# A change to a kernel

A Trainium2 kernel in Tile for eight cores. Each change is traced through the code before it is run; then its result is given, and at the end why.

## The inputs

From the reference program:

~~~python
D_MODEL = 1024
BATCH = 1
SEQ = 512
DEPTH = 2
GRID_W = 64
CTX_LEN = 256
EPS = 1e-6
N_MOD = 9
D_FF = 2816
D_CONV = 512
CONV_W = 3
MLA_HEADS = 8
MLA_NOPE = 64
MLA_ROPE = 32
MLA_V = 64
MLA_Q_RANK = 256
MLA_KV_RANK = 128
MLA_SCALE = (MLA_NOPE + MLA_ROPE) ** -0.5
ROPE_BASE = 10000.0
Q_BLOCK = 128
EVEN_Q_START = 3 * D_CONV
EVEN_KV_START = EVEN_Q_START + MLA_Q_RANK
D_EVEN_IN = EVEN_KV_START + MLA_KV_RANK + MLA_ROPE
D_EVEN_OUT = D_CONV + MLA_HEADS * MLA_V
HGRN_HEADS = 8
HGRN_EXPAND = 128
D_HGRN = HGRN_HEADS * HGRN_EXPAND
HGRN_SCALE = HGRN_EXPAND ** -0.5
HGRN_CHUNK = 64
D_ODD_IN = 5 * D_HGRN
N_EVEN = (DEPTH + 1) // 2
N_ODD = DEPTH // 2
kernel_name = "hybrid_conv_mla_hgrn2_macaron_dit"
_drawn_inputs = setup_float32
def setup_float32(seed: int = 0) -> dict:
    key = jax.random.key(0)
    ks = jax.random.split(key, 22)
    def nrm(k, shape, scale=1.0):
        return jax.random.normal(k, shape, jnp.float32) * scale
    def w(k, shape, fan_in, scale=1.0):
        return nrm(k, shape, scale * fan_in ** -0.5)
    def gain(k, shape):
        return 1.0 + nrm(k, shape, 0.02)
    return {
        "x": nrm(ks[0], (BATCH, SEQ, D_MODEL)),
        "c": nrm(ks[1], (BATCH, D_MODEL)),
        "ctx": nrm(ks[2], (BATCH, CTX_LEN, D_MODEL)),
        "c_ctx": nrm(ks[3], (D_MODEL,)),
        "ada_w": w(ks[4], (DEPTH, D_MODEL, N_MOD * D_MODEL), D_MODEL, 0.5),
        "ada_b": nrm(ks[5], (DEPTH, N_MOD * D_MODEL), 0.02),
        "norm_g": gain(ks[6], (DEPTH, 3, D_MODEL)),
        "ffn_w1": w(ks[7], (DEPTH, 2, D_MODEL, D_FF), D_MODEL),
        "ffn_w3": w(ks[8], (DEPTH, 2, D_MODEL, D_FF), D_MODEL),
        "ffn_w2": w(ks[9], (DEPTH, 2, D_FF, D_MODEL), D_FF),
        "even_w_in": w(ks[10], (N_EVEN, D_MODEL, D_EVEN_IN), D_MODEL),
        "even_conv_w": w(ks[11], (N_EVEN, CONV_W, D_CONV), CONV_W),
        "mla_q_norm_g": gain(ks[12], (N_EVEN, MLA_Q_RANK)),
        "mla_w_uq": w(ks[13], (N_EVEN, MLA_Q_RANK, MLA_HEADS * (MLA_NOPE + MLA_ROPE)), MLA_Q_RANK),
        "mla_kv_norm_g": gain(ks[14], (N_EVEN, MLA_KV_RANK)),
        "mla_w_ukv": w(ks[15], (N_EVEN, MLA_KV_RANK, MLA_HEADS * (MLA_NOPE + MLA_V)), MLA_KV_RANK),
        "even_w_out": w(ks[16], (N_EVEN, D_EVEN_OUT, D_MODEL), D_EVEN_OUT),
        "odd_w_in": w(ks[17], (N_ODD, D_MODEL, D_ODD_IN), D_MODEL),
        "hgrn_lb_logits": nrm(ks[18], (DEPTH, 2, D_HGRN), 0.1),
        "hgrn_g_norm_g": gain(ks[19], (N_ODD, HGRN_EXPAND)),
        "odd_w_out": w(ks[20], (N_ODD, D_HGRN, D_MODEL), D_HGRN),
        "final_norm_g": gain(ks[21], (D_MODEL,)),
    }
def setup_float32(seed=0):
    import zlib
    import numpy as np
    out = dict(_drawn_inputs(seed))
    spreads = {}
    factors = {'ctx': 4.694,
     'norm_g': 3.933,
     'mla_q_norm_g': 23.147,
     'mla_kv_norm_g': 24.458,
     'hgrn_lb_logits': 3.88,
     'hgrn_g_norm_g': 54.945,
     'final_norm_g': 7.603}
    for name, (base, spread) in spreads.items():
        noise = np.random.default_rng([zlib.crc32(name.encode()), seed]).standard_normal(out[name].shape)
        drawn = base * np.exp(spread * noise) if base else spread * noise
        out[name] = __import__('jax').numpy.asarray(drawn.astype(out[name].dtype))
    for name, factor in factors.items():
        out[name] = (out[name] * factor).astype(out[name].dtype)
    return out
def setup_inputs():
    return {k: jnp.asarray(v).astype(jnp.bfloat16) for k, v in setup_float32(0).items()}
~~~

## The kernel

This version passes the check below. Parts that the changes do not touch are left out, as marked.

~~~python
import numpy as np
import ml_dtypes
import concourse.bass as bass
from concourse import mybir
dt = mybir.dt
ALU = mybir.AluOpType
AF = mybir.ActivationFunctionType
AX = mybir.AxisListType
F32, F16, BF, FR, I32 = dt.float32, dt.float16, dt.bfloat16, dt.float32r, dt.int32
GROUPS = [list(range(8))]
EPS = 1e-6
MLA_SCALE = 96 ** -0.5
HG_SCALE = 128 ** -0.5
def input_shard_spec():
    C = ("core_a", "core_b", "hbm")
    return {
        "ffn_w1": (None, None, None, C),
        "ffn_w3": (None, None, None, C),
        "ffn_w2": (None, None, C, None),
        "even_conv_w": (None, None, C),
        "mla_w_uq": (None, None, C),
        "mla_w_ukv": (None, None, C),
        "odd_w_out": (None, C, None),
        "hgrn_lb_logits": (None, None, C),
    }
def _rope():
    inv = (10000.0 ** (-np.arange(8, dtype=np.float32) / 8)).astype(np.float32)
    tok = np.arange(512)
    ang = np.stack([(tok // 64)[:, None] * inv, (tok % 64)[:, None] * inv], 1).astype(np.float32)
    c = np.repeat(np.cos(ang)[:, :, None, :], 2, 2).reshape(512, 32)
    s = np.repeat(np.sin(ang)[:, :, None, :], 2, 2).reshape(512, 32)
    q = np.zeros((64, 768), np.float32)
    q[0:32, 0:512] = c.T
    q[32:64, 0:512] = s.T
    q[0:32, 512:] = 1.0
    return q
def _masks():
    s = np.arange(128)[:, None]
    t = np.arange(128)[None]
    same = (s // 64) == (t // 64)
    return np.stack([same & (s <= t), same & (s >= t)], 1).astype(np.uint16)
def kernel(tc, ins, outs):
    nc = tc.nc
    V, A, T, SP = nc.vector, nc.scalar, nc.tensor, nc.sync
    pid = SP.partition_id()
# ... lines 46 to 48 left out
    idh_d = nc.inline_tensor(eye.astype(np.float16), name="idh_d")
    idb_d = nc.inline_tensor(eye.astype(ml_dtypes.bfloat16), name="idb_d")
    CH = 100000
    with tc.sbuf_pool(name="cst", bufs=1) as C, tc.sbuf_pool(name="wt", bufs=1) as W, \
            tc.sbuf_pool(name="act", bufs=1) as P, tc.sbuf_pool(name="wk", bufs=2) as K, \
            tc.psum_pool(name="pm", bufs=1) as PM:
        def ps_mm(tag="mm"):
            return PM.tile([128, 512], F32, name=tag, tag=tag, bufs=2 if tag == "mm" else 3)
        def ps_st(shape, d=F32):
            return PM.tile(shape, d, name="st", tag="st", bufs=3)
        def ps_ys():
            return PM.tile([128, 8, 32], F32, name="ys", tag="st", bufs=3)
        def mx(shape, d=F32):
            return PM.tile(shape, d, name="mx", tag="mx", bufs=3)
        last = [None]
        def mm(*a, **k):
            last[0] = T.matmul(*a, **k)
            return last[0]
        def dep(later, earlier):
            tc.add_manual_dep(later.ins, earlier.ins.name,
                              mybir.DependencyInfo(mybir.DependencyClass.Sync, mybir.DependencyReason.DATA), reason="pace")
        def ld(out, in_):
            d = SP.dma_start(out=out, in_=in_)
            if last[0] is not None:
                dep(d, last[0])
            return d
        Q = []
        def tick(n=1):
            for _ in range(n):
                if Q:
                    Q.pop(0)()
        def gather(dst, src, pat, stream, kind="repeat"):
            with tc.collective(replica_groups=GROUPS, shared_outs=[dst], sems=1, stream=stream) as cc:
                inc = cc.remote_dma_broadcast_einops(dst, src, remote_sem=cc.sems[0], **{kind: pat})
                cc.wait_inc(cc.sems[0], inc, acquire=[dst])
        cc_ = C.tile([128, 2, 8], BF, name="cc_")
        A.dma_start(out=cc_[:, 0, :], in_=ins["c"][0, :].rearrange("(p k) -> p k", k=8))
        A.dma_start(out=cc_[:, 1, :], in_=ins["c_ctx"].rearrange("(p k) -> p k", k=8))
        idb = C.tile([128, 128], BF, name="idb")
        A.dma_start(out=idb[:], in_=idb_d[:, :])
        ada0a = W.tile([128, 8, 256], BF, name="ada0a")
        SP.dma_start(out=ada0a[:], in_=ins["ada_w"][0, :, bass.ds(pid * 256, 256)].rearrange("(p k) n -> p k n", k=8))
        xrow = P.tile([96, 1024], BF, name="xrow", tag="xrow")
        SP.dma_start(out=xrow[64:96], in_=ins["ctx"][0, bass.ds(pid * 32, 32), :])
        for g in range(2):
            SP.dma_start(out=xrow[g * 32:(g + 1) * 32], in_=ins["x"][0, bass.ds(pid * 32 + g * 256, 32), :])
        rows = C.tile([128, 128], BF, name="rows")
        V.memset(rows[:], 0.0)
        A.dma_start(out=rows[0:48], in_=ins["norm_g"].rearrange("l j (k p) -> (l j k) p", p=128))
        A.dma_start(out=rows[48:56], in_=ins["final_norm_g"].rearrange("(k p) -> k p", p=128))
        A.dma_start(out=rows[56:58], in_=ins["mla_q_norm_g"].rearrange("o (k p) -> (o k) p", p=128))
        A.dma_start(out=rows[58:59], in_=ins["mla_kv_norm_g"][:, :])
        A.dma_start(out=rows[59:60], in_=ins["hgrn_g_norm_g"][:, :])
        SP.dma_start(out=rows[60:62], in_=ins["ada_b"][0, bass.ds(pid * 256, 256)].rearrange("(m p) -> m p", p=128))
        SP.dma_start(out=rows[62:69], in_=ins["ada_b"][0, bass.ds(pid * 896 + 2048, 896)].rearrange("(m p) -> m p", p=128))
        SP.dma_start(out=rows[69:78], in_=ins["ada_b"][1, bass.ds(pid * 1152, 1152)].rearrange("(m p) -> m p", p=128))
        A.dma_start(out=rows[78:82], in_=ins["hgrn_lb_logits"].rearrange("l d p -> (l d) p"))
        A.dma_start(out=rows[82:85, 0:64], in_=ins["even_conv_w"][0])
        idh = C.tile([128, 128], F16, name="idh")
        A.dma_start(out=idh[:], in_=idh_d[:, :])
        qtab = C.tile([128, 768], F32, name="qtab")
        mask = C.tile([128, 2, 2, 128], dt.uint16, name="mask")
        w13, w2 = {}, {}
        def ffn_pieces(l, j):
            w13[l, j] = W.tile([128, 2, 8, 352], BF, name=f"w13_{l}{j}", tag="w13", bufs=2)
            w2[l, j] = W.tile([128, 3, 1024], BF, name=f"w2_{l}{j}", tag="w2", bufs=2)
            a, b = w13[l, j], w2[l, j]
            f2 = ins["ffn_w2"][l, j]
            return [lambda: ld(a[:, 0], ins["ffn_w1"][l, j].rearrange("(k p) f -> p k f", p=128)),
                    lambda: ld(a[:, 1], ins["ffn_w3"][l, j].rearrange("(k p) f -> p k f", p=128)),
                    lambda: (ld(b[:, 0:2], f2[0:256].rearrange("(k p) f -> p k f", p=128)),
                             ld(b[0:96, 2], f2[256:352]))]
        ffn_tiles = {}
        f00 = ffn_pieces(0, 0)
        f00[0]()
        f00[1]()
        adab = W.tile([128, 8, 896], BF, name="ada0b", tag="ada")
        ewin = ins["even_w_in"][0]
        win0 = W.tile([128, 8, 672], BF, name="win0", tag="win")
        wc, wcv = win0[:, :, 0:416], win0[:, :, 416:672]
        wuq = W.tile([128, 2, 96], BF, name="wuq")
        wukv = W.tile([128, 128], BF, name="wukv")
        wo = [W.tile([128, 1024], BF, name=f"wo{l}") for l in range(2)]
        ada1 = {}
        wod = {}
        def ada0b_piece(i):
            ld(adab[:, 2 * i:2 * i + 2], ins["ada_w"][0].rearrange("(p k) n -> p k n", k=8)[:, 2 * i:2 * i + 2, bass.ds(pid * 896 + 2048, 896)])
        def ada1_piece(i):
            if not ada1:
                ada1[0] = W.tile([128, 8, 1152], BF, name="ada1", tag="ada")
            ld(ada1[0][:, 2 * i:2 * i + 2], ins["ada_w"][1].rearrange("(p k) n -> p k n", k=8)[:, 2 * i:2 * i + 2, bass.ds(pid * 1152, 1152)])
        def conv_piece(i, o):
            ld(wcv[:, :, i * 64:(i + 1) * 64], ewin[:, bass.ds(pid * 64 + o, 64)].rearrange("(k p) f -> p k f", p=128))
        def small_piece():
            ld(wuq[:], ins["mla_w_uq"][0].rearrange("(k p) f -> p k f", p=128))
            ld(wukv[:], ins["mla_w_ukv"][0])
            ld(qtab[64:128], qtab_d[:, :])
            for h in range(2):
                ld(wo[0][h * 64:(h + 1) * 64], ins["even_w_out"][0, bass.ds(pid * 64 + h * 512, 64), :])
        def wod_piece(i):
            if not wod:
                wod[0] = W.tile([128, 8, 5, 128], BF, name="wod", tag="win")
            ld(wod[0][:, :, i, :], ins["odd_w_in"][0][:, bass.ds(pid * 128 + i * 1024, 128)].rearrange("(k p) f -> p k f", p=128))
        def small2_piece():
            for j in range(2):
                ld(mask[:, :, j, :], mask_d[:, :, :])
            ld(wo[1][:], ins["odd_w_out"][0])
        ones = {}
        for n in (1024, 256, 128):
            ones[n] = C.tile([128, 128], FR, name=f"ones{n}")
            V.memset(ones[n][:].bitcast(F32), 1.0 / n)
        one1 = C.tile([1, 128], FR, name="one1")
        V.memset(one1[:].bitcast(F32), 1.0)
        epsr = C.tile([1, 256], FR, name="epsr")
        V.memset(epsr[:].bitcast(F32), EPS)
        cs = C.tile([128, 2, 8], F32, name="cs")
        A.activation(cs[:], cc_[:], AF.Tanh, scale=0.5)
        V.scalar_tensor_tensor(cs[:], cs[:], 1.0, cc_[:], ALU.add, ALU.mult)
        V.tensor_scalar(cs[:], cs[:], 0.5, None, ALU.mult)
        sc = C.tile([128, 8, 4], F16, name="sc")
        V.tensor_copy(sc[:, :, 0:2], cs[:].rearrange("p v k -> p k v"))
        V.tensor_tensor(sc[:, :, 2:4], cs[:].rearrange("p v k -> p k v"), sc[:, :, 0:2], ALU.subtract)
        X = [P.tile([128, 8, 32], F32, name=f"X{g}") for g in range(3)]
        xps = mx([128, 8, 96], BF)
        for k in range(8):
            T.transpose(xps[:, k, :], xrow[:, k * 128:(k + 1) * 128], idb[0:96, 0:96])
        for g in (2, 0, 1):
            V.tensor_copy(X[g][:], xps[:, :, g * 32:(g + 1) * 32])
        vps = ps_st([128, 128], BF)
        T.transpose(vps[:], rows[:], idb[:])
        vec = C.tile([128, 128], F32, name="vec")
        V.tensor_copy(vec[:], vps[:])
        ng = vec[:, 0:48].rearrange("p (l j k) -> p l j k", l=2, j=3)
        MOD = {}
        for l in range(2):
            MOD[l] = [C.tile([128, 3, 2, 8], F32, name=f"{n}{l}") for n in ("am", "bm", "gm")]
        def ada_mods(l, m0, n, wt, brow):
            ps = ps_st([128, n, 4])
            for m in range(n):
                for k in range(8):
                    mm(ps[:, m, :], lhsT=wt[:, k, m * 128:(m + 1) * 128], rhs=sc[:, k, :], start=k == 0, stop=k == 7)
            lo = C.tile([128, n, 2], F32, name=f"alo{l}{m0}")
            A.copy(lo[:], ps[:, :, 2:4])
            V.tensor_tensor(lo[:], lo[:], vec[:, brow:brow + n].unsqueeze(2).to_broadcast([128, n, 2]), ALU.add)
            snd = C.tile([128, n, 2], F32, name=f"asnd{l}{m0}")
            V.tensor_tensor(snd[:], ps[:, :, 0:2], lo[:], ALU.add)
            allm = C.tile([128, 8, 2 * n], F32, name=f"mods{l}{m0}")
            gather(allm[:], snd[:].rearrange("p m v -> p (m v)"), "R p f -> S p R f", "m")
            mv = allm[:].rearrange("p r (i v) -> p (r i) v", v=2).rearrange("p (m k) v -> p m v k", k=8)
            am, bm, gm = MOD[l]
            def sel(c):
                js = [j for j in range(3) if m0 <= 3 * j + c < m0 + n]
                if not js:
                    return None, None
                f = 3 * js[0] + c - m0
                return slice(js[0], js[-1] + 1), mv[:, f:f + 3 * len(js) - 2:3]
            j, s = sel(1)
            for v in range(2):
                V.scalar_tensor_tensor(am[:, j, v], s[:, :, v], 1.0, ng[:, l, j, :], ALU.add, ALU.mult)
            j, s = sel(0)
            for v in range(2):
                V.tensor_copy(bm[:, j, v], s[:, :, v])
            j, s = sel(2)
            if s is not None:
                for v in range(2):
                    V.tensor_scalar(gm[:, 0:3:2, v], s[:, 0:3:2, v], 0.5, None, ALU.mult)
                V.tensor_copy(gm[:, 1], s[:, 1])
        def rsqrt(ms, n):
            y = K.tile([128, 64], F32, name="ry")
            V.tensor_scalar(y[:, 0:n].bitcast(I32), ms.bitcast(I32), -0.5, float(0x5F3759DF), ALU.mult, ALU.add)
            t = K.tile([128, 64], F32, name="rt")
            for _ in range(2):
                V.tensor_tensor(t[:, 0:n], y[:, 0:n], y[:, 0:n], ALU.mult)
                V.scalar_tensor_tensor(t[:, 0:n], t[:, 0:n], -0.5, ms, ALU.mult, ALU.mult)
                V.scalar_tensor_tensor(y[:, 0:n], t[:, 0:n], 1.5, y[:, 0:n], ALU.add, ALU.mult)
            return y
        def b_t(ap, n=32):
            return ap.unsqueeze(2).to_broadcast([128, 8, n])
        def rms(g, gain, out, bias=None):
            sq = K.tile([128, 8, 32], FR, name="sq")
            A.activation(sq[:], X[g][:], AF.Square)
            xa = K.tile([128, 8, 32], F32, name="xa")
            V.tensor_tensor(xa[:], X[g][:], b_t(gain), ALU.mult)
            st = ps_st([128, 32])
            for k in range(8):
                mm(st[:], lhsT=ones[1024][:], rhs=sq[:, k, :], start=k == 0, stop=False)
            mm(st[:], lhsT=one1[:], rhs=epsr[:, 0:32], start=False, stop=True)
            rs = rsqrt(st[:], 32)
            rb = rs[:, 0:32].unsqueeze(1).to_broadcast([128, 8, 32])
            if bias is None:
                V.tensor_tensor(out, xa[:], rb, ALU.mult)
            else:
                V.tensor_tensor(xa[:], xa[:], rb, ALU.mult)
                V.tensor_tensor(out, xa[:], b_t(bias), ALU.add)
        UO = [P.tile([128, 8, 32], F16, name=f"UO{g}") for g in range(3)]
        UA = [P.tile([128, 8, 8, 32], F16, name=f"UA{g}") for g in range(3)]
        RCV = [P.tile([128, 8, 256], F16, name=f"RCV{g}") for g in range(3)]
        PART = [P.tile([128, 8, 8, 32], F16, name=f"PART{g}") for g in range(3)]
        def norm_gather(g, l, j):
            with tc.high_priority(offset=CH):
                am, bm, _ = MOD[l]
                v = 1 if g == 2 else 0
                rms(g, am[:, j, v, :], UO[g][:], bm[:, j, v, :])
                gather(UA[g][:].rearrange("p r k t -> p r (k t)"), UO[g][:].rearrange("p k t -> p (k t)"),
                       "R p f -> S p R f", f"g{g}")
        def scatter(g, terms, tag):
            n = len(terms)
            for d2 in range(4):
                pt = ps_mm(tag)
                for jj in range(2):
                    d = 2 * d2 + jj
                    for m, (lh, rh) in enumerate(terms):
                        mm(pt[:, jj * 256:(jj + 1) * 256], lhsT=lh[:, d * 128:(d + 1) * 128], rhs=rh, start=m == 0, stop=m == n - 1)
                o = PART[g][:, :, 2 * d2:2 * d2 + 2, :].rearrange("p s k t -> p k s t")
                i = pt[:].rearrange("p (k s t) -> p k s t", k=2, s=8)
                if d2 % 2 == 0:
                    A.copy(o, i)
                else:
                    V.tensor_copy(o, i)
                tick()
            gather(RCV[g][:], PART[g][:].rearrange("p s k t -> p s (k t)"), "R p S f -> S p R f", f"g{g}", "rearrange")
        def fin(g, l, j):
            with tc.high_priority(offset=CH):
                ys = ps_ys()
                for r in range(8):
                    mm(ys[:].rearrange("p k t -> p (k t)"), lhsT=idh[:], rhs=RCV[g][:, r, :], start=r == 0, stop=r == 7)
                t = K.tile([128, 8, 32], F32, name="nt")
                V.tensor_tensor(t[:], ys[:], b_t(MOD[l][2][:, j, 1 if g == 2 else 0, :]), ALU.mult)
                V.tensor_tensor(X[g][:], X[g][:], t[:], ALU.add)
        def gemm(g, l, j, tag="mm", tanh=False, first=None):
            w_a, w_b = w13[l, j], w2[l, j]
            h = K.tile([128, 3, 256], F16, name="h" + tag)
            for m in range(3):
                M = 128 if m < 2 else 96
                pt = ps_mm(tag)
                for w in range(2):
                    for k in range(8):
                        mm(pt[0:M, w * 256:(w + 1) * 256], lhsT=w_a[:, w, k, m * 128:m * 128 + M],
                           rhs=UA[g][:, :, k, :], start=k == 0, stop=k == 7)
                        if first and m == w == k == 0:
                            first()
                s = K.tile([128, 256], F32, name="s" + tag)
                if tanh:
                    A.activation(s[0:M], pt[0:M, 0:256], AF.Tanh, scale=0.5)
                    V.scalar_tensor_tensor(s[0:M], s[0:M], 1.0, pt[0:M, 0:256], ALU.add, ALU.mult)
                    V.scalar_tensor_tensor(h[0:M, m, :], s[0:M], 0.5, pt[0:M, 256:512], ALU.mult, ALU.mult)
                else:
                    A.activation(s[0:M], pt[0:M, 0:256], AF.Silu)
                    V.tensor_tensor(h[0:M, m, :], s[0:M], pt[0:M, 256:512], ALU.mult)
                tick()
            scatter(g, [(w_b[0:(128, 128, 96)[m], m], h[0:(128, 128, 96)[m], m, :]) for m in range(3)], tag)
        wq = W.tile([128, 2, 128], FR, name="wq")
        wkv = W.tile([128, 128], FR, name="wkv")
        def mix0_weights():
            V.tensor_copy(wcv[:, :, 192:224], wc[:, :, 384:416])
            for i in range(2):
                V.tensor_scalar(wq[:, i, 0:96], wuq[:, i], vec[:, 56 + i:57 + i], None, ALU.mult)
            for a in range(2):
                o = 16 * a
                V.tensor_scalar(wcv[:, :, 224 + o:232 + o], wc[:, :, 392 + o:400 + o], -1.0, None, ALU.mult)
                V.tensor_copy(wcv[:, :, 232 + o:240 + o], wc[:, :, 384 + o:392 + o])
                V.tensor_scalar(wq[:, :, 96 + o:104 + o], wq[:, :, 72 + o:80 + o], -1.0, None, ALU.mult)
                V.tensor_copy(wq[:, :, 104 + o:112 + o], wq[:, :, 64 + o:72 + o])
            V.tensor_scalar(wkv[:], wukv[:], vec[:, 58:59], None, ALU.mult)
        CA = [P.tile([128, 8, 96], FR, name=f"CA{g}", tag=f"CA{g}") for g in range(3)]
        KT = P.tile([128, 768], FR, name="KT", tag="KT")
        QT = [P.tile([96, 256], FR, name=f"QT{g}") for g in range(3)]
        VV = P.tile([128, 6, 64], F16, name="VV")
        AB = [P.tile([128, 256], F16, name=f"AB{g}") for g in range(3)]
        gv = P.tile([64, 514 + 258], F32, name="gv", tag="gv")
        gb = P.tile([64, 768], F32, name="gb", tag="gb")
        for o in (0, 513, 514, 771):
            V.memset(gv[:, o:o + 1], 0.0)
        def latents(g):
            with tc.high_priority(offset=CH):
                cps = ps_st([128, 3, 32])
                for i in range(3):
                    for k in range(8):
                        mm(cps[:, i, :], lhsT=wc[:, k, i * 128:(i + 1) * 128], rhs=UO[g][:, k, :], start=k == 0, stop=k == 7)
                csq = K.tile([128, 3, 32], FR, name="csq")
                A.activation(csq[:], cps[:], AF.Square)
                cst = ps_st([128, 2, 32])
                for k in range(2):
                    mm(cst[:, 0, :], lhsT=ones[256][:], rhs=csq[:, k, :], start=k == 0, stop=False)
                mm(cst[:, 0, :], lhsT=one1[:], rhs=epsr[:, 0:32], start=False, stop=True)
                mm(cst[:, 1, :], lhsT=ones[128][:], rhs=csq[:, 2, :], start=True, stop=False)
                mm(cst[:, 1, :], lhsT=one1[:], rhs=epsr[:, 0:32], start=False, stop=True)
                rs = rsqrt(cst[:].rearrange("p a b -> p (a b)"), 64)
                csend = K.tile([128, 3, 32], FR, name="csend")
                V.tensor_tensor(csend[:, 0:2], cps[:, 0:2], rs[:, 0:32].unsqueeze(1).to_broadcast([128, 2, 32]), ALU.mult)
                V.tensor_tensor(csend[:, 2], cps[:, 2], rs[:, 32:64], ALU.mult)
                gather(CA[g][:], csend[:].rearrange("p i t -> p (i t)"), "R p f -> S p R f", f"c{g}")
        def conv_in(g):
            with tc.high_priority(offset=CH):
                s_ = slice(g * 256, (g + 1) * 256)
                p2 = mx([128, 512])
                for k in range(8):
                    mm(p2[:, 0:256], lhsT=wcv[:, k, 128:256], rhs=UA[g][:, :, k, :], start=k == 0, stop=k == 7)
                for k in range(8):
                    mm(p2[:, 256:512], lhsT=wcv[:, k, 0:128], rhs=UA[g][:, :, k, :], start=k == 0, stop=k == 7)
                kr = K.tile([128, 2, 256], F32, name="rope", tag="rope")
                V.tensor_tensor(kr[64:96, 0], p2[64:96, 0:256], qtab[64:96, s_], ALU.mult)
                V.tensor_tensor(kr[64:96, 1], p2[96:128, 0:256], qtab[96:128, s_], ALU.mult)
                V.tensor_tensor(KT[64:96, s_], kr[64:96, 0], kr[64:96, 1], ALU.add)
                vs = K.tile([64, 256], F32, name="vs", tag="vs")
                A.copy(vs[:], p2[0:64, 0:256])
                A.copy(gb[:, s_], p2[64:128, 256:512])
                o = 1 + g * 256 if g < 2 else 515
                V.tensor_tensor(gv[:, o:o + 256], p2[0:64, 256:512], vs[:], ALU.mult)
        def conv(g0, n):
            o = 514 if g0 == 2 else 0
            ct = K.tile([64, 512], F32, name="ct", tag="ct", bufs=1)
            V.tensor_scalar(ct[:, 0:n], gv[:, o:o + n], vec[0:64, 82:83], None, ALU.mult)
            for i in (1, 2):
                V.scalar_tensor_tensor(ct[:, 0:n], gv[:, o + i:o + i + n], vec[0:64, 82 + i:83 + i], ct[:, 0:n], ALU.mult, ALU.add)
            for g in range(g0, g0 + n // 256):
                c0 = (g - g0) * 256
                V.tensor_tensor(AB[g][0:64], ct[:, c0:c0 + 256], gb[:, g * 256:(g + 1) * 256], ALU.mult)
        def qkv(g):
            with tc.high_priority(offset=CH):
                s_ = slice(g * 256, (g + 1) * 256)
                ck = K.tile([128, 256], FR, name="ck", tag="ck")
                A.copy(ck[:].rearrange("p (r t) -> p r t", r=8), CA[g][:, :, 64:96])
                pq = mx([128, 512])
                for i in range(2):
                    mm(pq[:, 0:256], lhsT=wq[:, i, :], rhs=CA[g][:, :, i * 32:(i + 1) * 32], start=i == 0, stop=i == 1)
                mm(pq[0:64, 256:512], lhsT=wkv[:, 0:64], rhs=ck[:], start=True, stop=True)
                A.copy(KT[0:64, s_], pq[0:64, 256:512])
                A.copy(QT[g][0:64], pq[0:64, 0:256])
                q1 = K.tile([128, 2, 256], F32, name="rope", tag="rope")
# ... lines 379 to 385 left out
        def attend(g):
            with tc.high_priority(offset=CH):
                parts = ([(0, 512)] if g < 2 else []) + [(512, 768)]
                n = len(parts)
                for qi in range(2):
                    m_ = K.tile([128, 8], F32, name="mxs")
# ... lines 392 to 398 left out
                    pr = K.tile([128, 768], F16, name="pr", tag="pr")
# ... lines 400 to 404 left out
                    dg = K.tile([128, 128], F16, name="dg")
                    V.tensor_scalar(dg[:], idh[:], m_[:, 5:6], None, ALU.mult)
                    lo = parts[0][0] // 128
                    pT = K.tile([128, 6, 128], F16, name="pT", tag="pT")
                    for a in range(lo, 6, 3) if n == 2 else (4,):
                        e = min(a + 3, 6)
                        tp = mx([128, 3, 128])
                        for i in range(a, e):
                            mm(tp[:, i - a, :], lhsT=pr[:, i * 128:(i + 1) * 128], rhs=dg[:], start=True, stop=True)
                        (A.copy if a else V.tensor_copy)(pT[:, a:e], tp[:, 0:e - a])
                    po = ps_st([128, 128])
                    for i in range(lo, 6):
                        mm(po[64:128, :], lhsT=VV[:, i, :], rhs=pT[:, i, :], start=i == lo, stop=i == 5)
                    V.tensor_copy(AB[g][64:128, qi * 128:(qi + 1) * 128], po[64:128, :])
                    tick()
        hg = {}
        def hg_setup():
            d = C.tile([128, 2], F32, name="ld")
            V.tensor_tensor(d[:], vec[:, 78:80], vec[:, 80:82], ALU.subtract)
            th = C.tile([128, 2], F32, name="omt")
            A.activation(th[:], d[:], AF.Tanh, scale=0.5)
            oh = C.tile([128, 2], F32, name="oh")
            V.tensor_scalar(oh[:], th[:], 0.25, 0.25, ALU.mult, ALU.add)
            ob = C.tile([128, 2], F32, name="ob")
            V.tensor_scalar(ob[:], oh[:], -1.0, 1.0, ALU.mult, ALU.add)
            qc = C.tile([128, 2], F32, name="qc")
            V.tensor_scalar(qc[:], oh[:], -HG_SCALE, None, ALU.mult)
            gn = C.tile([128, 1], F32, name="gn")
            V.tensor_scalar(gn[:], vec[:, 59:60], 0.5, None, ALU.mult)
            d0 = C.tile([128, 512], F32, name="d0")
            V.memset(d0[:], 1.0)
            V.memset(d0[:].rearrange("p (c t) -> p c t", c=8)[:, :, 0:1], 0.0)
            att = P.tile([128, 2, 2, 2, 128], F16, name="ATT")
            V.memset(att[:], 0.0)
            gs_ = P.tile([128, 2, 256], F32, name="GS", tag="KT")
            GS.extend(gs_[:, g] for g in range(2))
            kk_ = P.tile([128, 3, 2, 256], BF, name="KK", tag="CA2")
            KK.extend(kk_[:, g] for g in range(3))
            qq_ = P.tile([128, 2, 3, 256], BF, name="QQ", tag="gv")
            QQ.extend(qq_[:, g, 0:2] for g in range(2))
            QI.extend(qq_[:, g, 2] for g in range(2))
            it_ = P.tile([128, 6, 128], F16, name="IT", tag="gb")
            dsb_ = P.tile([128, 4, 128], F16, name="DSB")
            ST.extend(P.tile([128, 12, 128], F16, name=f"ST{dr}", tag=f"CA{dr}") for dr in range(2))
            kt_ = [P.tile([128, 4, 128], BF, name=f"kt{dr}") for dr in range(2)]
            for t in kt_:
                V.memset(t[:], 0.0)
            hg.update(it=it_, kt=kt_, dsb=dsb_, oh=oh, ob=ob, qc=qc, gn=gn, d0=d0, att=att)
        GS, KK, QQ, QI, ST = [], [], [], [], []
        PL = P.tile([128, 3, 2, 4], F32, name="PL")
        DS = {}
        order = [[8, 9, 10, 11] + list(range(8)), [11, 10, 9, 8] + list(range(7, -1, -1))]
        pos = [{c: n for n, c in enumerate(o)} for o in order]
        def hg_in(g):
            with tc.high_priority(offset=CH):
                w = wod[0]
                def proj(pt, i):
                    for k in range(8):
                        mm(pt, lhsT=w[:, k, i, :], rhs=UA[g][:, :, k, :], start=k == 0, stop=k == 7)
# ... lines 464 to 466 left out
                th = K.tile([128, 512], F32, name="th", tag="rope")
# ... lines 468 to 470 left out
                if g < 2:
                    pq = mx([128, 512])
                    proj(pq[:, 0:256], 4)
                    tg = K.tile([128, 256], F32, name="tg", tag="ck")
# ... lines 475 to 477 left out
                lf = K.tile([128, 2, 256], F32, name="lf", bufs=1)
                for dr in range(2):
                    A.activation(lf[:, dr], th[:, dr * 256:(dr + 1) * 256], AF.Ln, bias=hg["ob"][:, dr:dr + 1], scale=hg["oh"][:, dr:dr + 1])
                b = K.tile([128, 2, 256], F32, name="b", bufs=1)
# ... lines 482 to 484 left out
                en = K.tile([128, 512], F32, name="en", tag="ct", bufs=1)
                A.activation(en[:], b[:].rearrange("p d t -> p (d t)"), AF.Exp, scale=-1.0)
                V.scalar_tensor_tensor(KK[g].rearrange("p d t -> p (d t)"), th[:], 1.0, en[:], ALU.subtract, ALU.mult)
                iv = K.tile([128, 256], F16, name="iv")
# ... lines 489 to 493 left out
                def plb(dr):
                    return PL[:, g, dr].unsqueeze(2).to_broadcast([128, 4, 64])
                def c4(ap):
                    return ap.rearrange("p (c t) -> p c t", c=4)
                kend = K.tile([128, 256], BF, name="kend")
# ... lines 499 to 517 left out
                if g < 2:
                    ep = K.tile([128, 512], F32, name="ep", bufs=1)
# ... lines 520 to 530 left out
        def states(dr, ns):
            for n in ns:
                c = order[dr][n]
                if n == 0:
                    V.tensor_copy(ST[dr][:, 0, :], DS[dr, c])
                else:
                    V.scalar_tensor_tensor(ST[dr][:, n, :], ST[dr][:, n - 1, :], PL[:, c // 4, dr, c % 4:c % 4 + 1], DS[dr, c], ALU.mult, ALU.add)
        YS = [P.tile([128, 256], F16, name=f"YS{g}") for g in range(2)]
        def hg_out(g):
            with tc.high_priority(offset=CH):
                po = mx([128, 256])
                for hf in range(2):
                    o = po[:, hf * 128:(hf + 1) * 128]
                    for dr in range(2):
                        mm(o, lhsT=hg["it"][:, 2 * g + hf, :], rhs=hg["att"][:, g, dr, hf, :], start=dr == 0, stop=False)
                    for cc2 in range(2):
                        c = 4 * g + 2 * hf + cc2
                        t0 = (2 * hf + cc2) * 64
                        for dr in range(2):
                            mm(po[:, t0:t0 + 64], lhsT=ST[dr][:, pos[dr][c] - 1, :],
                               rhs=(QQ[g][:, 0], QI[g])[dr][:, t0:t0 + 64], start=False, stop=cc2 == 1 and dr == 1)
                osq = K.tile([128, 256], FR, name="osq", tag="pr")
                A.activation(osq[:], po[:], AF.Square)
                st = ps_st([128, 256])
                mm(st[:], lhsT=ones[128][:], rhs=osq[:], start=True, stop=False)
                mm(st[:], lhsT=one1[:], rhs=epsr[:], start=False, stop=True)
                l_ = K.tile([128, 256], F32, name="lg", tag="pT")
                A.activation(l_[:], st[:], AF.Ln)
                A.activation(l_[:], l_[:], AF.Exp, scale=-0.5)
                t = K.tile([128, 256], F32, name="yt", tag="vs")
                V.scalar_tensor_tensor(t[:], po[:], hg["gn"][:], GS[g], ALU.mult, ALU.mult)
                V.tensor_tensor(YS[g][:], t[:], l_[:], ALU.mult)
                scatter(g, [(wo[1], YS[g][:])], "mx")
        c, a_, b_ = 2, 0, 1
        def first():
            f00[2]()
            for i in range(4):
                ada0b_piece(i)
        ada_mods(0, 0, 2, ada0a, 60)
        for g in (c, a_, b_):
            norm_gather(g, 0, 0)
        Q += [lambda: ld(wc, ewin[:, 1536:1952].rearrange("(k p) f -> p k f", p=128))]
        for i, o in enumerate((512, 0, 1024)):
            Q.append(lambda i=i, o=o: conv_piece(i, o))
        Q += [small_piece] + ffn_pieces(0, 1) + [lambda i=i: ada1_piece(i) for i in range(4)]
        gemm(c, 0, 0, first=first, tanh=True)
        with tc.high_priority(offset=CH):
            ada_mods(0, 2, 7, adab, 62)
            mix0_weights()
        fin(c, 0, 0)
        norm_gather(c, 0, 1)
        latents(c)
        gemm(a_, 0, 0, tanh=True)
        conv_in(c)
        qkv(c)
# ... lines 586 to 588 left out
        attend(c)
        with tc.high_priority(offset=CH):
            conv(2, 256)
            scatter(c, [(wo[0], AB[c][:])], "mx")
        gemm(b_, 0, 0, tanh=True)
        conv_in(a_)
        fin(c, 0, 1)
# ... lines 596 to 601 left out
        qkv(b_)
        Q += ffn_pieces(1, 0) + [lambda i=i: wod_piece(i) for i in (2, 3, 1, 4, 0)] + [small2_piece]
        for g in (a_, b_):
            attend(g)
            with tc.high_priority(offset=CH):
                if g == a_:
                    conv(0, 512)
                scatter(g, [(wo[0], AB[g][:])], "mx")
        gemm(c, 0, 1, tanh=True)
        ada_mods(1, 0, 9, ada1[0], 69)
        hg_setup()
        for g in (a_, b_):
            fin(g, 0, 1)
            norm_gather(g, 0, 2)
        fin(c, 0, 2)
        norm_gather(c, 1, 0)
        gemm(a_, 0, 1)
        fin(a_, 0, 2)
        norm_gather(a_, 1, 0)
        gemm(c, 1, 0, tag="mx", tanh=True)
        gemm(b_, 0, 1)
        fin(c, 1, 0)
        norm_gather(c, 1, 1)
# ... lines 625 to 646 left out
        FA = W.tile([64, 8, 1024], BF, name="FA", tag="ada")
        fs = P.tile([64, 1024], BF, name="fs", tag="xrow")
        for g in (b_, a_):
            gemm(g, 1, 1)
            fin(g, 1, 2)
            with tc.high_priority(offset=CH):
                fo = K.tile([128, 8, 32], BF, name="fo")
                rms(g, vec[:, 48:56], fo[:])
                fp = mx([32, 1024], BF)
                for k in range(8):
                    T.transpose(fp[:, k * 128:(k + 1) * 128], fo[:, k], idb[:])
                p_ = slice(g * 32, g * 32 + 32)
                A.copy(fs[p_, 0:512], fp[:, 0:512])
                V.tensor_copy(fs[p_, 512:1024], fp[:, 512:1024])
                gather(FA[p_], fs[p_], "R p f -> S p R f", f"g{g}")
            SP.dma_start(out=outs[0][0, g * 256:(g + 1) * 256, :].rearrange("(r t) d -> t r d", r=8), in_=FA[p_])
~~~

## The check

Each version is built for the chip and then run in the instruction-level simulator with its race detector on. The run must end, and the outputs must be finite and agree with the reference within bounds. A version can fail by a data race, a semaphore race, a deadlock, NaN or inf, wrong values, a read of memory that it has not written, or a refusal by the build. The simulator fills memory that was never written with NaN and refuses most reads of bytes that still belong to an earlier tile. Tile gives a tile its slot at its first write; tiles of one tag take their slots in the order in which the code first writes them, while other ready work may be reordered; a deadlock over slots is found when the kernel is built.

## Change 1, to the kernel above

~~~diff
--- before.py
+++ after.py
@@ -92,20 +92,21 @@
         SP.dma_start(out=xrow[64:96], in_=ins["ctx"][0, bass.ds(pid * 32, 32), :])
         for g in range(2):
             SP.dma_start(out=xrow[g * 32:(g + 1) * 32], in_=ins["x"][0, bass.ds(pid * 32 + g * 256, 32), :])
-        rows = C.tile([128, 128], BF, name="rows")
+        rowa = C.tile([50, 128], BF, name="rowa")
+        A.dma_start(out=rowa[0:48], in_=ins["norm_g"].rearrange("l j (k p) -> (l j k) p", p=128))
+        SP.dma_start(out=rowa[48:50], in_=ins["ada_b"][0, bass.ds(pid * 256, 256)].rearrange("(m p) -> m p", p=128))
+        rows = C.tile([35, 128], BF, name="rows")
         V.memset(rows[:], 0.0)
-        A.dma_start(out=rows[0:48], in_=ins["norm_g"].rearrange("l j (k p) -> (l j k) p", p=128))
-        A.dma_start(out=rows[48:56], in_=ins["final_norm_g"].rearrange("(k p) -> k p", p=128))
-        A.dma_start(out=rows[56:58], in_=ins["mla_q_norm_g"].rearrange("o (k p) -> (o k) p", p=128))
-        A.dma_start(out=rows[58:59], in_=ins["mla_kv_norm_g"][:, :])
-        A.dma_start(out=rows[59:60], in_=ins["hgrn_g_norm_g"][:, :])
-        SP.dma_start(out=rows[60:62], in_=ins["ada_b"][0, bass.ds(pid * 256, 256)].rearrange("(m p) -> m p", p=128))
-        SP.dma_start(out=rows[62:69], in_=ins["ada_b"][0, bass.ds(pid * 896 + 2048, 896)].rearrange("(m p) -> m p", p=128))
-        SP.dma_start(out=rows[69:78], in_=ins["ada_b"][1, bass.ds(pid * 1152, 1152)].rearrange("(m p) -> m p", p=128))
-        A.dma_start(out=rows[78:82], in_=ins["hgrn_lb_logits"].rearrange("l d p -> (l d) p"))
-        A.dma_start(out=rows[82:85, 0:64], in_=ins["even_conv_w"][0])
+        late = [
+            lambda: SP.dma_start(out=rows[0:7], in_=ins["ada_b"][0, bass.ds(pid * 896 + 2048, 896)].rearrange("(m p) -> m p", p=128)),
+            lambda: SP.dma_start(out=rows[7:16], in_=ins["ada_b"][1, bass.ds(pid * 1152, 1152)].rearrange("(m p) -> m p", p=128)),
+            lambda: SP.dma_start(out=rows[16:24], in_=ins["final_norm_g"].rearrange("(k p) -> k p", p=128)),
+            lambda: SP.dma_start(out=rows[24:26], in_=ins["mla_q_norm_g"].rearrange("o (k p) -> (o k) p", p=128)),
+            lambda: SP.dma_start(out=rows[26:27], in_=ins["mla_kv_norm_g"][:, :]),
+            lambda: SP.dma_start(out=rows[27:28], in_=ins["hgrn_g_norm_g"][:, :]),
+            lambda: SP.dma_start(out=rows[28:32], in_=ins["hgrn_lb_logits"].rearrange("l d p -> (l d) p")),
+            lambda: SP.dma_start(out=rows[32:35, 0:64], in_=ins["even_conv_w"][0])]
         idh = C.tile([128, 128], F16, name="idh")
-        A.dma_start(out=idh[:], in_=idh_d[:, :])
         qtab = C.tile([128, 768], F32, name="qtab")
         mask = C.tile([128, 2, 2, 128], dt.uint16, name="mask")
         w13, w2 = {}, {}
@@ -116,12 +117,15 @@
             f2 = ins["ffn_w2"][l, j]
             return [lambda: ld(a[:, 0], ins["ffn_w1"][l, j].rearrange("(k p) f -> p k f", p=128)),
                     lambda: ld(a[:, 1], ins["ffn_w3"][l, j].rearrange("(k p) f -> p k f", p=128)),
-                    lambda: (ld(b[:, 0:2], f2[0:256].rearrange("(k p) f -> p k f", p=128)),
-                             ld(b[0:96, 2], f2[256:352]))]
+                    lambda: ld(b[:, 0:2], f2[0:256].rearrange("(k p) f -> p k f", p=128)),
+                    lambda: ld(b[0:96, 2], f2[256:352])]
         ffn_tiles = {}
         f00 = ffn_pieces(0, 0)
         f00[0]()
         f00[1]()
+        for f in late:
+            f()
+        SP.dma_start(out=idh[:], in_=idh_d[:, :])
         adab = W.tile([128, 8, 896], BF, name="ada0b", tag="ada")
         ewin = ins["even_w_in"][0]
         win0 = W.tile([128, 8, 672], BF, name="win0", tag="win")
@@ -155,12 +159,15 @@
             ld(wo[1][:], ins["odd_w_out"][0])
         ones = {}
         for n in (1024, 256, 128):
-            ones[n] = C.tile([128, 128], FR, name=f"ones{n}")
-            V.memset(ones[n][:].bitcast(F32), 1.0 / n)
-        one1 = C.tile([1, 128], FR, name="one1")
-        V.memset(one1[:].bitcast(F32), 1.0)
-        epsr = C.tile([1, 256], FR, name="epsr")
-        V.memset(epsr[:].bitcast(F32), EPS)
+            ones[n] = C.tile([128, 128], BF, name=f"ones{n}")
+            V.memset(ones[n][:], 1.0 / n)
+        e_hi = float(ml_dtypes.bfloat16(8 * EPS))
+        epsr = C.tile([128, 2, 256], BF, name="epsr")
+        V.memset(epsr[:, 0], e_hi)
+        V.memset(epsr[:, 1], 8 * EPS - e_hi)
+        def add_eps(ps, n):
+            for i in range(2):
+                mm(ps, lhsT=ones[1024][:], rhs=epsr[:, i, 0:n], start=False, stop=i == 1)
         cs = C.tile([128, 2, 8], F32, name="cs")
         A.activation(cs[:], cc_[:], AF.Tanh, scale=0.5)
         V.scalar_tensor_tensor(cs[:], cs[:], 1.0, cc_[:], ALU.add, ALU.mult)
@@ -174,11 +181,16 @@
             T.transpose(xps[:, k, :], xrow[:, k * 128:(k + 1) * 128], idb[0:96, 0:96])
         for g in (2, 0, 1):
             V.tensor_copy(X[g][:], xps[:, :, g * 32:(g + 1) * 32])
-        vps = ps_st([128, 128], BF)
-        T.transpose(vps[:], rows[:], idb[:])
-        vec = C.tile([128, 128], F32, name="vec")
-        V.tensor_copy(vec[:], vps[:])
-        ng = vec[:, 0:48].rearrange("p (l j k) -> p l j k", l=2, j=3)
+        vpa = ps_st([128, 50], BF)
+        T.transpose(vpa[:], rowa[:], idb[0:50, 0:50])
+        veca = C.tile([128, 50], F32, name="veca")
+        V.tensor_copy(veca[:], vpa[:])
+        vec = C.tile([128, 35], F32, name="vec")
+        def late_vec():
+            vps = ps_st([128, 35], BF)
+            T.transpose(vps[:], rows[:], idb[0:35, 0:35])
+            V.tensor_copy(vec[:], vps[:])
+        ng = veca[:, 0:48].rearrange("p (l j k) -> p l j k", l=2, j=3)
         MOD = {}
         for l in range(2):
             MOD[l] = [C.tile([128, 3, 2, 8], F32, name=f"{n}{l}") for n in ("am", "bm", "gm")]
@@ -189,7 +201,7 @@
                     mm(ps[:, m, :], lhsT=wt[:, k, m * 128:(m + 1) * 128], rhs=sc[:, k, :], start=k == 0, stop=k == 7)
             lo = C.tile([128, n, 2], F32, name=f"alo{l}{m0}")
             A.copy(lo[:], ps[:, :, 2:4])
-            V.tensor_tensor(lo[:], lo[:], vec[:, brow:brow + n].unsqueeze(2).to_broadcast([128, n, 2]), ALU.add)
+            V.tensor_tensor(lo[:], lo[:], brow.unsqueeze(2).to_broadcast([128, n, 2]), ALU.add)
             snd = C.tile([128, n, 2], F32, name=f"asnd{l}{m0}")
             V.tensor_tensor(snd[:], ps[:, :, 0:2], lo[:], ALU.add)
             allm = C.tile([128, 8, 2 * n], F32, name=f"mods{l}{m0}")
@@ -225,14 +237,14 @@
         def b_t(ap, n=32):
             return ap.unsqueeze(2).to_broadcast([128, 8, n])
         def rms(g, gain, out, bias=None):
-            sq = K.tile([128, 8, 32], FR, name="sq")
+            sq = K.tile([128, 8, 32], BF, name="sq")
             A.activation(sq[:], X[g][:], AF.Square)
             xa = K.tile([128, 8, 32], F32, name="xa")
             V.tensor_tensor(xa[:], X[g][:], b_t(gain), ALU.mult)
             st = ps_st([128, 32])
             for k in range(8):
                 mm(st[:], lhsT=ones[1024][:], rhs=sq[:, k, :], start=k == 0, stop=False)
-            mm(st[:], lhsT=one1[:], rhs=epsr[:, 0:32], start=False, stop=True)
+            add_eps(st[:], 32)
             rs = rsqrt(st[:], 32)
             rb = rs[:, 0:32].unsqueeze(1).to_broadcast([128, 8, 32])
             if bias is None:
@@ -302,14 +314,14 @@
         def mix0_weights():
             V.tensor_copy(wcv[:, :, 192:224], wc[:, :, 384:416])
             for i in range(2):
-                V.tensor_scalar(wq[:, i, 0:96], wuq[:, i], vec[:, 56 + i:57 + i], None, ALU.mult)
+                V.tensor_scalar(wq[:, i, 0:96], wuq[:, i], vec[:, 24 + i:25 + i], None, ALU.mult)
             for a in range(2):
                 o = 16 * a
                 V.tensor_scalar(wcv[:, :, 224 + o:232 + o], wc[:, :, 392 + o:400 + o], -1.0, None, ALU.mult)
                 V.tensor_copy(wcv[:, :, 232 + o:240 + o], wc[:, :, 384 + o:392 + o])
                 V.tensor_scalar(wq[:, :, 96 + o:104 + o], wq[:, :, 72 + o:80 + o], -1.0, None, ALU.mult)
                 V.tensor_copy(wq[:, :, 104 + o:112 + o], wq[:, :, 64 + o:72 + o])
-            V.tensor_scalar(wkv[:], wukv[:], vec[:, 58:59], None, ALU.mult)
+            V.tensor_scalar(wkv[:], wukv[:], vec[:, 26:27], None, ALU.mult)
         CA = [P.tile([128, 8, 96], FR, name=f"CA{g}", tag=f"CA{g}") for g in range(3)]
         KT = P.tile([128, 768], FR, name="KT", tag="KT")
         QT = [P.tile([96, 256], FR, name=f"QT{g}") for g in range(3)]
@@ -325,14 +337,18 @@
                 for i in range(3):
                     for k in range(8):
                         mm(cps[:, i, :], lhsT=wc[:, k, i * 128:(i + 1) * 128], rhs=UO[g][:, k, :], start=k == 0, stop=k == 7)
-                csq = K.tile([128, 3, 32], FR, name="csq")
-                A.activation(csq[:], cps[:], AF.Square)
+                csf = K.tile([128, 3, 32], F32, name="csf")
+                A.activation(csf[:], cps[:], AF.Square)
+                csq = K.tile([128, 3, 2, 32], BF, name="csq")
+                V.tensor_copy(csq[:, :, 0], csf[:])
+                V.tensor_tensor(csq[:, :, 1], csf[:], csq[:, :, 0], ALU.subtract)
                 cst = ps_st([128, 2, 32])
-                for k in range(2):
-                    mm(cst[:, 0, :], lhsT=ones[256][:], rhs=csq[:, k, :], start=k == 0, stop=False)
-                mm(cst[:, 0, :], lhsT=one1[:], rhs=epsr[:, 0:32], start=False, stop=True)
-                mm(cst[:, 1, :], lhsT=ones[128][:], rhs=csq[:, 2, :], start=True, stop=False)
-                mm(cst[:, 1, :], lhsT=one1[:], rhs=epsr[:, 0:32], start=False, stop=True)
+                for i in range(4):
+                    mm(cst[:, 0, :], lhsT=ones[256][:], rhs=csq[:, i // 2, i % 2], start=i == 0, stop=False)
+                add_eps(cst[:, 0, :], 32)
+                for i in range(2):
+                    mm(cst[:, 1, :], lhsT=ones[128][:], rhs=csq[:, 2, i], start=i == 0, stop=False)
+                add_eps(cst[:, 1, :], 32)
                 rs = rsqrt(cst[:].rearrange("p a b -> p (a b)"), 64)
                 csend = K.tile([128, 3, 32], FR, name="csend")
                 V.tensor_tensor(csend[:, 0:2], cps[:, 0:2], rs[:, 0:32].unsqueeze(1).to_broadcast([128, 2, 32]), ALU.mult)
@@ -358,9 +374,9 @@
         def conv(g0, n):
             o = 514 if g0 == 2 else 0
             ct = K.tile([64, 512], F32, name="ct", tag="ct", bufs=1)
-            V.tensor_scalar(ct[:, 0:n], gv[:, o:o + n], vec[0:64, 82:83], None, ALU.mult)
+            V.tensor_scalar(ct[:, 0:n], gv[:, o:o + n], vec[0:64, 32:33], None, ALU.mult)
             for i in (1, 2):
-                V.scalar_tensor_tensor(ct[:, 0:n], gv[:, o + i:o + i + n], vec[0:64, 82 + i:83 + i], ct[:, 0:n], ALU.mult, ALU.add)
+                V.scalar_tensor_tensor(ct[:, 0:n], gv[:, o + i:o + i + n], vec[0:64, 32 + i:33 + i], ct[:, 0:n], ALU.mult, ALU.add)
             for g in range(g0, g0 + n // 256):
                 c0 = (g - g0) * 256
                 V.tensor_tensor(AB[g][0:64], ct[:, c0:c0 + 256], gb[:, g * 256:(g + 1) * 256], ALU.mult)
@@ -420,7 +436,7 @@
         hg = {}
         def hg_setup():
             d = C.tile([128, 2], F32, name="ld")
-            V.tensor_tensor(d[:], vec[:, 78:80], vec[:, 80:82], ALU.subtract)
+            V.tensor_tensor(d[:], vec[:, 28:30], vec[:, 30:32], ALU.subtract)
             th = C.tile([128, 2], F32, name="omt")
             A.activation(th[:], d[:], AF.Tanh, scale=0.5)
             oh = C.tile([128, 2], F32, name="oh")
@@ -430,7 +446,7 @@
             qc = C.tile([128, 2], F32, name="qc")
             V.tensor_scalar(qc[:], oh[:], -HG_SCALE, None, ALU.mult)
             gn = C.tile([128, 1], F32, name="gn")
-            V.tensor_scalar(gn[:], vec[:, 59:60], 0.5, None, ALU.mult)
+            V.tensor_scalar(gn[:], vec[:, 27:28], 0.5, None, ALU.mult)
             d0 = C.tile([128, 512], F32, name="d0")
             V.memset(d0[:], 1.0)
             V.memset(d0[:].rearrange("p (c t) -> p c t", c=8)[:, :, 0:1], 0.0)
@@ -549,11 +565,11 @@
                         for dr in range(2):
                             mm(po[:, t0:t0 + 64], lhsT=ST[dr][:, pos[dr][c] - 1, :],
                                rhs=(QQ[g][:, 0], QI[g])[dr][:, t0:t0 + 64], start=False, stop=cc2 == 1 and dr == 1)
-                osq = K.tile([128, 256], FR, name="osq", tag="pr")
+                osq = K.tile([128, 256], BF, name="osq", tag="pr")
                 A.activation(osq[:], po[:], AF.Square)
                 st = ps_st([128, 256])
                 mm(st[:], lhsT=ones[128][:], rhs=osq[:], start=True, stop=False)
-                mm(st[:], lhsT=one1[:], rhs=epsr[:], start=False, stop=True)
+                add_eps(st[:], 256)
                 l_ = K.tile([128, 256], F32, name="lg", tag="pT")
                 A.activation(l_[:], st[:], AF.Ln)
                 A.activation(l_[:], l_[:], AF.Exp, scale=-0.5)
@@ -564,19 +580,21 @@
         c, a_, b_ = 2, 0, 1
         def first():
             f00[2]()
+            f00[3]()
             for i in range(4):
                 ada0b_piece(i)
-        ada_mods(0, 0, 2, ada0a, 60)
+        ada_mods(0, 0, 2, ada0a, veca[:, 48:50])
         for g in (c, a_, b_):
             norm_gather(g, 0, 0)
+        gemm(c, 0, 0, first=first, tanh=True)
+        late_vec()
         Q += [lambda: ld(wc, ewin[:, 1536:1952].rearrange("(k p) f -> p k f", p=128))]
         for i, o in enumerate((512, 0, 1024)):
             Q.append(lambda i=i, o=o: conv_piece(i, o))
         Q += [small_piece] + ffn_pieces(0, 1) + [lambda i=i: ada1_piece(i) for i in range(4)]
-        gemm(c, 0, 0, first=first, tanh=True)
-        with tc.high_priority(offset=CH):
-            ada_mods(0, 2, 7, adab, 62)
-            mix0_weights()
+        ada_mods(0, 2, 7, adab, vec[:, 0:7])
+        tick(5)
+        mix0_weights()
         fin(c, 0, 0)
         norm_gather(c, 0, 1)
         latents(c)
@@ -608,7 +626,7 @@
                     conv(0, 512)
                 scatter(g, [(wo[0], AB[g][:])], "mx")
         gemm(c, 0, 1, tanh=True)
-        ada_mods(1, 0, 9, ada1[0], 69)
+        ada_mods(1, 0, 9, ada1[0], vec[:, 7:16])
         hg_setup()
         for g in (a_, b_):
             fin(g, 0, 1)
@@ -651,7 +669,7 @@
             fin(g, 1, 2)
             with tc.high_priority(offset=CH):
                 fo = K.tile([128, 8, 32], BF, name="fo")
-                rms(g, vec[:, 48:56], fo[:])
+                rms(g, vec[:, 16:24], fo[:])
                 fp = mx([32, 1024], BF)
                 for k in range(8):
                     T.transpose(fp[:, k * 128:(k + 1) * 128], fo[:, k], idb[:])
~~~

### Trace

**Step 1. Hunks in order.**
- `rows` [128,128] splits into `rowa` [50,128] (norm_g, first ada_b part) and `rows` [35,128], memset then filled by the `late` list; the `idh` load moves.
- `ffn_pieces` returns four closures in place of three; `late` and `idh` are issued on SP after `f00[1]()`.
- `ones` become BF; `one1` goes; `epsr` becomes [128,2,256] BF; `add_eps` is new.
- `vec` splits into `veca` [128,50] and `vec` [128,35], the latter filled by `late_vec`; both transposes use PSUM tag `st`.
- `ada_mods` takes an AP as `brow`.
- `rms`: `sq` becomes BF. `latents`: new `csf`, and `csq` split in two BF halves. `hg_out`: `osq` becomes BF.
- `vec` columns are renumbered in `mix0_weights`, `conv`, `hg_setup` and the final `rms`.
- Main sequence: `gemm(c, 0, 0)` precedes the filling of `Q`; `late_vec()`, `ada_mods(0, 2, 7, ...)`, `tick(5)`, `mix0_weights()` follow without high priority.

**Step 2. Are all rows written before the transposes?** `rowa[0:48]` takes 2·3·8 = 48 rows; `rowa[48:50]` takes 256/128 = 2, which makes 50 of 50. In `rows`: 0:7 (896/128 = 7), 7:16 (1152/128 = 9), 16:24 (8), 24:26 (2), 26:27, 27:28, 28:32 (2·2), 32:35. The last fills only columns 0:64, but `V.memset(rows[:], 0.0)` covers 64:128. The DMAs follow the memset in code order and Tile tracks the overlap. No unwritten byte reaches either transpose.

**Step 3. Are the transposes legal?** `T.transpose(vpa[:], rowa[:], idb[0:50, 0:50])` contracts 50 partitions on both operands and gives [128,50] BF, matching the input dtype. The second gives [128,35] BF, an odd count. The Trainium skill warns that a 2-byte PE transpose writes pairs, and an odd count zeroes the half-word after the last element. Elements 0..33 form 17 aligned words; element 34 lands at byte 68 in the low half, and bytes 70–71 become zero. Does anything live there? Tile pads a PSUM tile to one bank, and `V.tensor_copy(vec[:], vps[:])` reads 35 elements only. So the values stand. Whether a builder refuses an odd count is not stated by the Trainium skill; this stays a small open risk.

**Step 4. Column renumbering.** Old 48:56, 56+i, 58, 59, 62, 69, 78:82, 82+i become 16:24, 24+i, 26, 27, 0, 7, 28:32, 32+i. Against step 2: final_norm 16:24, q_norm 24:26, kv_norm 26, g_norm 27, ada_b parts 0:7 and 7:16, logits 28:32, conv 32:35. `vec[:, 28:30]` minus `vec[:, 30:32]` is layer 0 minus layer 1, as before. The conv's last scalar is `vec[0:64, 34:35]`, within 35. `ng = veca[:, 0:48]` keeps its layout. All agree.

**Step 5. Is `vec` read before `late_vec`?** `ada_mods(0, 0, 2, ada0a, veca[:, 48:50])` and the three `norm_gather` calls read `veca` and MOD[0] only. `gemm(c, 0, 0)` reads no `vec`. `late_vec()` comes next, then every printed `vec` reader. `brow.unsqueeze(2)` gets [128,2], [128,7], [128,9], matching n of 2, 7, 9.

**Step 6. Epsilon.** Each `add_eps` matmul sums 128 partitions times 1/1024, which is 1/8, times 8·EPS in two BF parts: EPS to about 2^-17 relative. Both operands are BF with K = 128; `epsr[:, i, 0:n]` is [128,32] or [128,256]. `start=False`, and `stop` only on i = 1, follow a group opened with `start=True`. In `cst`, column group 0 has ended before group 1's start clears the bank's bits. No accumulation is lost.

**Step 7. Precision of the squares.** `sq` BF carries relative rounding up to 2^-8 per term, summed over 1024 positive terms in fp32 PSUM; independent errors average to the order of 1e-4 on the mean and half that on the inverse root. `UO` is F16 anyway. `osq` averages 128 terms, a few 1e-4, before `YS` F16. In `latents`, where attention is sharp, `csq[:, :, 1] = csf - csq[:, :, 0]` restores about 16 bits. The loop i = 0..3 takes (0,0),(0,1),(1,0),(1,1), both ranks' halves; the second takes (2,0),(2,1). Constants 1/1024, 1/256, 1/128 are exact in BF. No value fault appears.

**Step 8. Does Q still load before use?** During `gemm(c, 0, 0)` Q is empty, so its seven ticks do nothing; `first()` directly calls `f00[2]`, `f00[3]` and the four `ada0b_piece`s, so `w2` and `adab` are written before `scatter` and `ada_mods` read them. Then Q holds 1 + 3 + 1 + 4 + 4 = 13. `tick(5)` pops wc, three conv pieces and `small_piece`. `mix0_weights` reads wc, wuq and wukv, all now written, and fills wcv 192:256 beside conv's 0:192. Without `tick(5)` this would be an unwritten read; that line closes it.

Eight remain. `gemm(a_, 0, 0)` has 3 + 4 = 7 ticks: four ffn(0,1) pieces, ada1 0..2. `attend(c)` ticks twice and pops ada1 3. Both are complete before `gemm(c, 0, 1)` and `ada_mods(1, ...)`.

**Step 9. The later Q.** ffn(1,0) now gives 4, plus 5 wod and small2: 10. The attend and scatter pairs for a_ and b_ give 2 + 4 + 2 + 4 = 12 ticks. The first `wod_piece` pops in `scatter(a_)`, the fifth pop, later than before relative to win0's readers. Lines 625 to 646, where ffn(1,1) presumably is queued, are left out; its extra closure cannot be counted there.

**Step 10. Slot or wait cycle?** `ada1` shares tag `ada` (one slot) with `adab`; its first write is in `gemm(a_)`, after `ada_mods(0, 2, 7)` has read adab in code. `ld` in `tick(5)` waits for `ada_mods`' last matmul, which needs only adab (loads gated on gemm's first matmul), `sc`, and an `st` slot. Tag `st` order: vpa, ps, three rms, vps, ps, then fin's `ys`. vps needs only the `late` DMAs, whose issuing depends on no matmul. So each holder can finish. Dropping high priority changes order among ready work, while fin(c)'s read of `gm` stays a tracked dependency. No cycle follows.

**Step 11. Orders and space.** `idh` is written on SP before `fin` reads it under the same name. Splitting the w2 load makes two disjoint DMAs, each tracked; rows 96:128 of piece 2 are never read, since `w_b[0:96, 2]` bounds it. `csf` adds 768 bytes over two slots, while `sq` saves 1024, `ones` 768 and `one1` 512; space falls. `osq` at 512 bytes fits tag `pr`.

**Step 12. Weighing.** No certain fault was found. The riskiest new access is `mix0_weights` reading freshly queued weights, closed by `tick(5)`. Residual risks are a build refusal over the 35-wide transpose and unseen uses of the changed names or of Q. The forecast is a pass.

Verdict before the run: it passes the check (chance of passing: 82 in 100).

### Result

The version passed the check.

## Why change 1 passed

A near version read memory that it had not written, or went out of bounds:

~~~text
concourse.bass_interp.WorkerFailure: Worker process crashed during simulation: 1 (exit code 1), 2 (exit code 1), 4 (exit code 1), 7 (exit code 1), 8 (exit code 1)
Worker 1 raised RuntimeError: Attempt to read data for sbuf tensor win0_144 (id: 18) accessed memory that's uninitialized
(The other workers' errors are in this exception's `raised`, and on stderr.)
~~~

From that version to this one:

~~~diff
--- before.py
+++ after.py
@@ -594,4 +594,5 @@
         Q += [small_piece] + ffn_pieces(0, 1) + [lambda i=i: ada1_piece(i) for i in range(4)]
         ada_mods(0, 2, 7, adab, vec[:, 0:7])
+        tick(5)
         mix0_weights()
         fin(c, 0, 0)
~~~

The easiest place to break is the point where `mix0_weights()` reads `wc`, `wuq` and `wukv`. Those tiles are loaded only when closures are popped from `Q`, and the change moves `gemm(c, 0, 0, first=first, tanh=True)` ahead of the lines that fill `Q`. The three ticks in that gemm and the four in its `scatter` therefore find an empty list, because `tick` does nothing unless `if Q:` holds. In the old order those seven ticks had already popped the first five pieces, which include the `wc` load and `small_piece`.

`tick(5)` now pops exactly the `wc` load, three `conv_piece` loads and `small_piece` before `mix0_weights()`. Tile takes its dependencies from accesses in code order, so a load traced later cannot feed an earlier read.

The near version differs by that one line. Its message names `win0_144` as uninitialized. `win0` holds both `wc` and `wcv`, and the first statement in `mix0_weights`, `V.tensor_copy(wcv[:, :, 192:224], wc[:, :, 384:416])`, reads `wc` with no load traced before it; that is the likely read, since the message names no instruction. The rule comes from the code and the message: a queued closure writes nothing until it is popped.

On a chip. No chip run of this version is shown, and a pass in the simulator leaves that open.

The trace in hindsight. The forecast was right. Step 8 decided it: 13 closures, five popped by `tick(5)`, and the unwritten read named before the near version showed it. The remaining eight are met by seven ticks in `gemm(a_, 0, 0)` and one in `attend(c)`; recounted, this agrees.

The sizes in step 11 hold: `sq` goes from 8·32·4 = 1024 bytes to 512 per slot and `K` has two slots, so it saves 1024 in total. The step leaves out `rowa`, which adds 256 bytes, and `vec` with `veca`, which falls; `epsr` stays at 1024 bytes and `csq` at 384 per slot. Space still falls. Its sentence that splitting the w2 load makes two DMAs is false: the old closure already issued both, and the change only puts them in two closures.

The result settles the 35-wide transpose doubt. Step 9 left the ffn(1,1) pieces uncounted, because their lines are left out.

To carry over. When a change moves a block whose ticks drain a load queue ahead of the code that fills it, recount the pops made before each first read of the queued tiles.
